# A change to a kernel

A Trainium2 kernel in raw Bass. Each change is traced through the code before it is run; then its result is given, and at the end why.

## The inputs

From the reference program:

~~~python
D_MODEL = 1024
BATCH = 1
SEQ = 128
DEPTH = 2
DEC_BATCH = 1
DEC_SEQ = 512
PAST_LEN = 128
GRID_W = 64
HEAD_DIM = 64
A_HEADS = 8
A_KV_HEADS = 2
B_HEADS = 8
NA_ROWS = 8
NA_COLS = 16
Q_BLOCK = 128
ROPE_THETA = 10000.0
D_INNER = 2 * D_MODEL
SSD_HEAD_DIM = 64
SSD_HEADS = D_INNER // SSD_HEAD_DIM
SSD_GROUPS = 4
SSD_STATE = 128
SSD_CONV = 5
SSD_CHUNK = 128
D_FF = 2816
N_MOD = 9
N_ATTN_LAYERS = (DEPTH + 1) // 2
N_SSD_LAYERS = DEPTH // 2
EPS = 1e-6
A_Q = A_HEADS * HEAD_DIM
A_KV = A_KV_HEADS * HEAD_DIM
B_W = B_HEADS * HEAD_DIM
ATTN_IN = A_Q + 2 * A_KV + 3 * B_W
ATTN_OUT = A_Q + B_W
SSD_BC = SSD_GROUPS * SSD_STATE
SSD_CONV_DIM = D_INNER + 2 * SSD_BC
SSD_IN = D_INNER + SSD_CONV_DIM + 2 * SSD_HEADS
kernel_name = "hybrid_flow_gqa_natten_ssd_macaron"
~~~

## The kernel

This version passes the check below. Parts that the changes do not touch are left out, as marked.

~~~python
import concourse.bass as bass
from concourse import mybir
from contextlib import ExitStack
import numpy as np
F32 = mybir.dt.float32
F32R = mybir.dt.float32r
ACT = mybir.ActivationFunctionType
ALU = mybir.AluOpType
AXX = mybir.AxisListType.X
D = 1024
KD = D // 128
CTX, LAT = 128, 512
T = CTX + LAT
C = T // 2
# ... lines 15 to 19 left out
NMOD = 9
MT = NMOD * KD
HEADS = 8
HD = 64
BLK = T // 128
ZT, XT, BCT = 16, 16, 8
FIRST_MODS = 16
# ... lines 27 to 53 left out
    units = []
# ... lines 55 to 67 left out
    at, freed, tenant, events = 0, {"dve": 0, "act": 0}, {}, 0
# ... lines 69 to 75 left out
        u.before = [tenant[b] for b in u.banks if b in tenant]
# ... lines 77 to 91 left out
class Steps:
    def __init__(self, eng, sem):
        self.eng, self.sem, self.n = eng, sem, 0
# ... lines 95 to 97 left out
    def wait(self):
        self.eng.wait_ge(self.sem, self.n)
# ... lines 100 to 113 left out
def attention_jobs():
# ... lines 115 to 117 left out
    jobs = [Job(i, *k) for i, k in enumerate(kinds)]
    n, tenant = 0, {}
    for job in jobs:
        job.g0 = n
        job.before = []
        for q in range(len(job.groups)):
            job.before.append(tenant.get(q))
# ... lines 125 to 128 left out
def build(nc, d, subs):
    phases = [p for s in subs for p in phases_of(s)]
    units = units_of(phases)
# ... lines 132 to 137 left out
    mod_at, t = {}, FIRST_MODS
    for u in units:
        if not u.place[0] and u.p.name in ("guA", "guB", "dnA"):
            mod_at[u.u] = list(range(t, min(2 * MT, t + (2 if u.p.name == "dnA" and u.p.s == 0 else 1))))
# ... lines 142 to 145 left out
    with ctx:
        def sb(name, shape, dt=F32):
            return ctx.enter_context(nc.sbuf_tensor(name, shape, dt))
        def sem(name):
            return ctx.enter_context(nc.semaphore(name))
# ... lines 151 to 157 left out
        nbuf = sb("nbuf", [128, 6 * C])
        dg = sb("dg", [128, 2, C])
        mod = sb("mod", [128, 2 * MT, 2])
        bmod = sb("bmod", [128, 2 * MT, 2])
        npre = sb("npre", [128, 6, KD, 2])
        npost = sb("npost", [128, 6, KD, 2])
        ga = sb("ga", [128, KD, 2])
# ... lines 165 to 169 left out
        mraw = sb("mraw", [128, 2, D])
        A0 = (nc.sbuf_base + 31) // 32 * 32
        area = sb("area", [128, (AREA + 32) // 4])
        def at(name, shape, off, dt=F32):
            return nc.alloc_sbuf_tensor_at(name, shape, dt, offset=A0 + off)
# ... lines 175 to 180 left out
        first_products = at("first_products", [128, D], 81920)
        sc = (at("sc0", [128, D], 2 * HB), at("sc1", [128, D], 89600))
        cst = sb("cst", [128, 3 * 128])
        gqk = sb("gqk", [128, 2])
        ident, hones, rotm = cst[:, 0:128], cst[:, 128:256], cst[:, 256:384]
# ... lines 186 to 193 left out
        sqb = at("sqb", [128, 2, T], 76288)
        rsb = at("rsb", [128, 2, T], 81408)
        ptr = (at("ptr", [128, 2 * T], 86528), nbuf[:, 0:2 * T])
        turned = at("turned", [128, LAT], 86528)
# ... lines 198 to 203 stand in the diff
        cv = at("cv", [128, 2, T + 4], 66624)
        yh = at("yh", [128, KD, T], 40960, F32R)
        yl = at("yl", [128, KD, T], 0, F32R)
        dtt = at("dtt", [128, BLK, 64], 83968)
# ... lines 208 to 216 left out
        mflat = mraw[:, :, :].rearrange("p a b -> p (a b)")
        tri = mflat[:, 1280:1792].rearrange("p (k l) -> p k l", k=4)
        neg, ex, up = at("neg", [128, T], 71776), at("ex", [128, T], 74336), at("up", [128, T], 76896)
        sp_max, sp_ln = nbuf[:, T:2 * T], nbuf[:, 2 * T:3 * T]
# ... lines 221 to 223 left out
        cols_d = nbuf[:, T:3 * T].rearrange("p (j r) -> p j r", j=BLK)
        hi_rows = nbuf[:, 0:T]
# ... lines 226 to 231 left out
        em = mraw
# ... lines 233 to 236 left out
        xtok = nbuf[:, 0:1024].rearrange("p (b c) -> p b c", b=2)
        ssq = nbuf[:, 1024:1024 + T]
# ... lines 239 to 242 left out
        sf = at_m("sf", [128, 2048], 0)
        sbw = at_m("sbw", [128, 4, 2048], 8192)
        ey = sb("ey", [128, 2, 3])
        st = sb("st", [128, 4, 4, 2])
        P = ctx.enter_context(nc.psum_tensor("P", [128, 8, 512], F32))
# ... lines 248 to 253 stand in the diff
        freed = {"dve": sem("freed_dve"), "act": sem("freed_act")}
        mod_mac = sem("mod_mac")
        consts = sem("consts")
        sc_in = sem("sc_in")
        silu_c = sem("silu_c")
        own = sem("own")
# ... lines 260 to 268 left out
        rb_ready = [sem("rb_ready0"), sem("rb_ready1")]
# ... lines 270 to 273 left out
        fac_ready = sem("fac_ready")
# ... lines 275 to 344 left out
        y_evac = sem("y_evac")
        y_done = sem("y_done")
        y_high = sem("y_high")
        y_split = sem("y_split")
# ... lines 349 to 354 stand in the diff
            return P[:, u.banks[0]:u.banks[0] + 2, 0:C] if len(u.hs) == 2 else P[:, u.banks[0], 0:C]
        def tokens(ap, u):
            return two(ap) if len(u.hs) == 2 else half(ap, u.hs[0])
        def half(ap, h):
# ... lines 359 to 381 left out
        PRE, POST = 0, 1
# ... lines 383 to 390 left out
        ADDED = {PRE: (2, 4, 6), POST: (1, 2, 3, 4, 5, 6)}
        DIRECT = {PRE: (1, 3, 5, 7), POST: (7,)}
# ... lines 393 to 396 left out
        def sq_slot(h, k):
            i = 3 * h + (1 + k % 2 if k else 0)
            return nbuf[:, C * i:C * i + C]
        SIDES = (((0, 0, CTX), (1, CTX, C)), ((1, C, T),))
        SHIFT = {s: MT * (s // 3) + 3 * KD * (s % 3) for s in range(6)}
        UPDATE = {0: {1: (0, 1), 2: (2, 3)}, 1: {1: (0,), 2: (1,), 3: (2,), 4: (3,)}}
# ... lines 403 to 408 stand in the diff
        PRE_SPREAD = {0: (4, 4), 1: (6, 5)}
        @block.sync
        def _(sp):
            def load_conditions():
# ... lines 413 to 432 stand in the diff
                                 (vc[:, :], d["vc"]), (trig[:, :, :], d["trig"])):
# ... lines 434 to 440 stand in the diff
                sp.wait_ge(unit_done, p.u0)
                sp.dma_start(sbw[:, 3, :], d["s0"][1]).then_inc(st_in, 16)
                sp.dma_start(sf[:, :], d["s0"][0]).then_inc(st_in, 16)
                sp.wait_ge(lo_done, p.u0 + 2)
                for b in range(4):
                    sp.wait_ge(z_out[b], 16 * len(z_units[b::4]))
                for i, (j, g) in enumerate(ITEMS):
                    if i >= 2:
                        sp.wait_ge(y_done, i - 1)
                    sp.dma_start(zin[:, i % 2, :, :], d["zspill"][4 * g:4 * g + 4][:, :, chunk(j)].rearrange("f p t -> p f t")).then_inc(z_back[i % 2], 16)
                    if 1 <= i <= GROUPS:
                        for w in range(2):
                            k = 2 * (i - 1) + w
                            sp.wait_ge(s_done, len(PREPASS) + k + 1)
                            sp.dma_start(d["s_ctx"][w][:, 512 * (i - 1):512 * i], so[:, k % 4, :]).then_inc(st_out[k % 4], 16)
                sp.wait_ge(y_done, len(ITEMS))
            mods_due = sorted(mod_at)
            for u in units:
                p = u.p
                if p.name == "aout" and u.u == p.u0 + 6:
                    sp.wait_ge(unit_done, p.u0 + 1)
# ... lines 462 to 468 stand in the diff
                    ssd_inputs(p)
                for v in mods_due:
                    if v + 2 == u.u:
                        for t in mod_at[v]:
                            load_mod(t)
            sp.wait_ge(x_ready[0], KD * (last_sub + 1))
            sp.dma_start(d["y"][:, :, 0:C], x[:, :, 0:C]).then_inc(out_sem, 16)
            sp.wait_ge(x_ready[1], KD * (last_sub + 1))
            sp.dma_start(d["y"][:, :, C:T], x[:, :, C:T]).then_inc(out_sem, 16)
            for b in range(4):
                sp.wait_ge(st_out[b], 32)
            sp.wait_ge(kv_out, 32)
            sp.wait_ge(out_sem, 32)
        @block.gpsimd
        def _(pool):
            G = nc.gpsimd
            def add_square(kind, s, h, k):
# ... lines 486 to 489 left out
                G.tensor_tensor(sq_slot(h, 0), sq_slot(h, 0), sq_slot(h, k), ALU.add).then_inc(ssq_add[h], 1)
# ... lines 491 to 500 left out
            def both(i, hf):
                pool.wait_ge(e_done, 4 * i + 2 * hf + 2)
                m = em[:, i % 2, 512 * hf:512 * hf + 512]
                G.tensor_tensor(m, m, eb, ALU.add).then_inc(em_add, 1)
            def offs(i):
                pool.wait_ge(offm_done, i - GROUPS + 1)
                G.tensor_tensor(toff[:, i % 2, 0:512], toff[:, i % 2, 0:512], toff[:, i % 2, 512:1024], ALU.add).then_inc(off_sum, 1)
            def squares(i):
                j, g = ITEMS[i]
                pool.wait_ge(g_sq, i + 1)
                own_pool(G.tensor_tensor(sq4[:, 0:256], sq4[:, 0:256], sq4[:, 256:512], ALU.add))
                own_pool.wait()
                if g == 0:
                    G.tensor_tensor(ssq[:, chunk(j)], sq4[:, 0:128], sq4[:, 128:256], ALU.add).then_inc(g_add, 1)
                else:
                    own_pool(G.tensor_tensor(sq4[:, 0:128], sq4[:, 0:128], sq4[:, 128:256], ALU.add))
                    own_pool.wait()
                    pool.wait_ge(g_add, i)
                    G.tensor_tensor(ssq[:, chunk(j)], ssq[:, chunk(j)], sq4[:, 0:128], ALU.add).then_inc(g_add, 1)
# ... lines 520 to 536 left out
            def window(s, place, s_next):
                where, i = place
                if where == "L0" and 2 <= i:
                    add_square(POST, s, 0, i - 1)
                if where == "L1" and 2 <= i:
                    add_square(POST, s, 1, i - 1)
                if where == "L1" and s_next is not None:
                    for k in SQUARES[0].get(i, ()):
                        if k in ADDED[PRE]:
                            add_square(PRE, s_next, 0, k)
            for h in range(2):
                for k in ADDED[PRE]:
                    add_square(PRE, 0, h, k)
            for u in units:
# ... lines 551 to 553 left out
                if u.place[0] == "F0" and s:
                    for k in SQUARES[1].get(u.place[1], ()):
                        if k in ADDED[PRE]:
                            add_square(PRE, s, 1, k)
# ... lines 558 to 560 left out
        def _(act):
            def high(u):
                act.wait_ge(arrived[u.u % 2], 16 * (u.u // 2 + 1))
                if u.u >= SPLITS:
                    act.wait_ge(unit_done, u.u - SPLITS + 1)
                n = u.p.nk * 128
                nc.scalar.copy(wh[:, u.u % SPLITS, 0:n], raw[:, u.u % 2, 0:n]).then_inc(hi_done, 1)
            def square(kind, s, h, k):
# ... lines 569 to 576 left out
                elif k - 2 in DIRECT[kind]:
                    act.wait_ge(sq_sum[h], direct_before(kind, s) + DIRECT[kind].index(k - 2) + 1)
                src = x if kind == PRE else ft
                nc.scalar.square(sq_slot(h, k), half(src[:, k, :], h)).then_inc(sq_done[h], 1)
            def post_factor(s, k):
                act.wait_ge(fac_ready, 2 * s + 2)
# ... lines 583 to 586 left out
            def root(kind, s, h):
                if kind == POST and s == 4:
                    act.wait_ge(g_var[h], 1)
                    nc.scalar.activation(r3[:, h, 0, :], r3[:, h, 1, :], ACT.Sqrt).then_inc(rt_done[h], 1)
                    return
                act.wait_ge(tot_done[h], norm_no(kind, s) + 1)
                act.wait_ge(consts, 1)
                nc.scalar.activation(r3[:, h, 0, :], norm_total(kind, s, h), ACT.Sqrt, bias=eps[:, 0:1], scale=1.0 / D).then_inc(rt_done[h], 1)
            def shifted(s, h, k):
                act.wait_ge(t_done[h], KD * s + k + 1)
                for c, t0, t1 in SIDES[h]:
                    ins = nc.scalar.activation(xh[:, k, t0:t1], ft[:, k, t0:t1], ACT.Identity, bias=mod[:, SHIFT[s] + k, c:c + 1])
                ins.then_inc(xh_done[h], 1)
# ... lines 600 to 633 left out
            def head_root(k):
# ... lines 635 to 638 left out
                nc.scalar.activation(two(r), P[:, 6:8, 0:C], ACT.Ln, bias=eps[:, 0:1], scale=1.0 / HD).then_inc(hq_log, 1)
                act.wait_ge(hq_log, k + 1)
                nc.scalar.activation(r, r, ACT.Exp, scale=-0.5).then_inc(hq_root, 1)
# ... lines 642 to 650 left out
            def exps(job):
# ... lines 652 to 655 left out
                for h in range(2):
                    nc.scalar.activation(pb[:, i % 2, h, 0:job.n], score(job)[:, h, :], ACT.Exp, bias=st[:, 1, q, h:h + 1],
                                         scale=1.0 if job.kind[0] == "n" else HD ** -0.5,
                                         accum_out=st[:, 2, q, h:h + 1]).then_inc(p_done, 1)
            def shares(job):
                i, q = job.i, job.i % 4
                act.wait_ge(rc_done, i - 15)
                for h in range(2):
                    p = pb[:, i % 2, h, 0:job.n]
                    nc.scalar.activation(p, p, ACT.Copy, scale=st[:, 3, q, h:h + 1]).then_inc(pn_done, 1)
            def turn(job):
# ... lines 667 to 669 left out
                for q, group in enumerate(job.groups):
# ... lines 671 to 721 left out
            def scan():
# ... lines 723 to 746 left out
                for i in range(-1, len(ITEMS)):
                    nxt = i + 1
                    if nxt < len(ITEMS):
                        act.wait_ge(x_tr, len(PREPASS) + nxt + 1)
                        if nxt >= 2:
                            act.wait_ge(diag_done, nxt - 1)
                            act.wait_ge(xw_done, max(n for n, x in enumerate(STATES) if n >= len(PREPASS) and x[0:2] <= ITEMS[nxt - 2]) + 1)
# ... lines 754 to 757 left out
                    if nxt < len(ITEMS):
                        exps(nxt, 1)
                        if ITEMS[nxt][1] == 0:
                            tokens_of(ITEMS[nxt][0])
# ... lines 762 to 780 stand in the diff
                    high(units[u.u + 2])
                where, i = u.place
                if p.name == "ain" and not where:
                    prepare(i - AHEAD)
                if where == "L0" and i:
                    post_square(s, 0, units[p.u0 + i - 1], i - 1)
# ... lines 787 to 792 stand in the diff
                if s == 2 and p.name == "guA" and u.u == p.u0 + 2 * AHEAD:
                    act.wait_ge(sc_in, 64)
                    for c in range(2):
                        nc.scalar.activation(sc[c][:, :], sc[c][:, :], ACT.Silu).then_inc(silu_c, 1)
                if p.name in ("guA", "guB") and u.n % 2 == 0:
# ... lines 798 to 800 left out
                    nc.scalar.activation(tokens(sg[:, u.event % 2, :], u), acc(u), ACT.Silu).then_inc(sg_done, 1)
                elif p.name == "sx":
# ... lines 803 to 813 left out
                    nc.scalar.activation(xs[:, n, 0:CTX], cv[:, b, 0:CTX], ACT.Silu)
                    nc.scalar.activation(xs[:, n, CTX:T], cv[:, b, CTX + 4:T + 4], ACT.Silu).then_inc(xs_done, 1)
                elif p.name in ("sz", "szB"):
# ... lines 817 to 824 left out
                    nc.scalar.activation(z, acc(u), ACT.Silu).then_inc(freed["act"], len(u.hs))
                    act.wait_ge(freed["act"], u.freed)
                    nc.scalar.activation(z, z, ACT.Copy, scale=gvec[:, n:n + 1]).then_inc(z_scaled, 1)
# ... lines 828 to 837 left out
            root(POST, last_sub, 1)
        @block.vector
        def _(dve):
# ... lines 841 to 844 left out
            def low(u):
                dve.wait_ge(arrived[u.u % 2], 16 * (u.u // 2 + 1))
                dve.wait_ge(hi_done, u.u + 1)
                n = u.p.nk * 128
                V.tensor_tensor(wl[:, u.u % SPLITS, 0:n], raw[:, u.u % 2, 0:n],
                                wh[:, u.u % SPLITS, 0:n].bitcast(F32), ALU.subtract).then_inc(lo_done, 1)
            def spread(kind, s, h):
                if kind == POST and s == 4:
                    dve.wait_ge(tot_done[h], norm_no(kind, s) + 1)
                    dve.wait_ge(g_eps, 1)
                    V.scalar_tensor_tensor(r3[:, h, 1, :], norm_total(kind, s, h), 1.0 / D, ey[:, h, :], ALU.mult, ALU.add).then_inc(g_var[h], 1)
                dve.wait_ge(rt_done[h], norm_no(kind, s) + 1)
                me(V.reciprocal(r3[:, h, 1, :], r3[:, h, 0, :]))
                me.wait()
                V.tensor_tensor(dg[:, h, 0:256].rearrange("p (b c) -> p b c", b=2), bc_mid(ident, 2), bc_last(r3[:, h, 1, 0:2], 128), ALU.mult)
                V.tensor_scalar(dg[:, h, 256:C], ident[:, 64:128], r3[:, h, 1, 2:3], None, ALU.mult).then_inc(dg_done[h], 1)
            def update(s, h, pair):
                dve.wait_ge(rb_ready[h], norm_no(POST, s) + 1)
                k = 2 * pair
                scale = norm_scale(POST, s, h)
                f2 = ft[:, k:k + 2, C * h:C * h + C]
                if h == 0:
                    dve.wait_ge(fac_done, KD * s + k + 2)
                    me(V.tensor_tensor(f2, f2, bc_mid(scale, 2), ALU.mult))
                else:
                    for j in (k, k + 1):
                        me(V.scalar_tensor_tensor(half(ft[:, j, :], h), half(ft[:, j, :], h), gp[:, j, 1:2], scale,
                                                  ALU.mult, ALU.mult))
                me.wait()
                x2 = x[:, k:k + 2, C * h:C * h + C]
                V.tensor_tensor(x2, x2, f2, ALU.add).then_inc(x_ready[h], 2)
            def normed(s, h, k):
                dve.wait_ge(rb_ready[h], norm_no(PRE, s) + 1)
                for c, t0, t1 in SIDES[h]:
                    ins = V.scalar_tensor_tensor(ft[:, k, t0:t1], x[:, k, t0:t1], ga[:, k, c:c + 1],
                                                 norm_scale(PRE, s, h)[:, t0 - C * h:t1 - C * h], ALU.mult, ALU.mult)
                ins.then_inc(t_done[h], 1)
            def lows(s, h, k):
                dve.wait_ge(xh_done[h], KD * s + k + 1)
                for c, t0, t1 in SIDES[h]:
                    ins = V.scalar_tensor_tensor(xl[:, k, t0:t1], ft[:, k, t0:t1], mod[:, SHIFT[s] + k, c:c + 1],
                                                 xh[:, k, t0:t1].bitcast(F32), ALU.add, ALU.subtract)
                ins.then_inc(xn_ready[h], 1)
            def window0(s, i):
                if i == 0:
                    spread(POST, s, 0)
                for pair in UPDATE[0].get(i, ()):
                    update(s, 0, pair)
                if s < last_sub:
                    if i == PRE_SCALE[0]:
                        spread(PRE, s + 1, 0)
                    for pair in NORMED[0].get(i, ()):
                        normed(s + 1, 0, 2 * pair)
                        normed(s + 1, 0, 2 * pair + 1)
                        if pair:
                            lows(s + 1, 0, 2 * pair - 2)
                            lows(s + 1, 0, 2 * pair - 1)
            def window1(s, i):
                if i == 0:
                    lows(s, 0, KD - 2)
                    lows(s, 0, KD - 1)
                    spread(POST, s - 1, 1)
                for pair in UPDATE[1].get(i, ()):
                    update(s - 1, 1, pair)
                if i == PRE_SCALE[1]:
                    spread(PRE, s, 1)
                for pair in NORMED[1].get(i, ()):
                    normed(s, 1, 2 * pair)
                    normed(s, 1, 2 * pair + 1)
                    if pair:
# ... lines 915 to 925 stand in the diff
            def head_norm(k):
                dve.wait_ge(attn_in, 16 * 4)
                dve.wait_ge(hq_root, k + 1)
                V.scalar_tensor_tensor(pt[:, k, :], pt[:, k, :], gqk[:, k // 4:k // 4 + 1], rsb[:, k % 2, :],
                                       ALU.mult, ALU.mult).then_inc(hq_norm, 1)
            def rope(k):
# ... lines 932 to 935 left out
                me.wait()
                dve.wait_ge(at_free, k + 1)
                V.tensor_tensor(pt[:, k, CTX:T], pt[:, k, CTX:T], turned[:, :], ALU.add).then_inc(roped, 1)
# ... lines 939 to 947 left out
            def front(job):
# ... lines 949 to 951 left out
                if job.kind == "nl":
# ... lines 953 to 955 left out
                    me(V.tensor_tensor(score(job)[:, :, 0:2 * WIN], score(job)[:, :, 0:2 * WIN], table, ALU.add))
                    me.wait()
                me(V.reduce_max(mx, score(job), AXX))
                me.wait()
                V.tensor_scalar(nm, mx, -1.0 if job.kind[0] == "n" else -HD ** -0.5, None, ALU.mult).then_inc(nm_done, 1)
            def shares(job):
# ... lines 962 to 968 left out
                me.wait()
# ... lines 970 to 972 left out
            def take(job):
                i = job.i
                o = P[:, out_bank(job), 0:128]
                if job.kind == "nl":
                    o = o.rearrange("p (c r) -> p r c", r=8)
                    hi, lo = [grid(m[:, job.to, CTX:T])[:, :, 16 * job.b:16 * job.b + 16] for m in (xh, xl)]
                else:
                    hi, lo = [queries(m[:, job.to, :], job) for m in (xh, xl)]
# ... lines 981 to 983 left out
                V.tensor_tensor(lo, o, hi.bitcast(F32), ALU.subtract).then_inc(o_done, 1)
# ... lines 985 to 993 left out
            def decays(m):
                if m == 0:
# ... lines 996 to 1000 left out
                    me.wait()
                    V.tensor_tensor(ng, ng, v, ALU.min).then_inc(sp_dve, 1)
                    dve.wait_ge(sp_act, 1)
                    V.tensor_scalar(u, e, 1.0, None, ALU.add).then_inc(sp_dve, 1)
                    dve.wait_ge(sp_dve, 2)
                    me(V.tensor_scalar(ng, u, -1.0, 1e-30, ALU.add, ALU.max))
                    me.wait()
                    me(V.tensor_scalar(v, ng, 1e-30, None, ALU.is_equal))
                    me(V.reciprocal(ng, ng))
                    me.wait()
                    dve.wait_ge(sp_act, 2)
                    me(V.tensor_tensor(ng, ng, ln, ALU.mult))
                    me.wait()
                    me(V.tensor_tensor(ng, ng, v, ALU.add))
                    me.wait()
                    me(V.tensor_tensor(ng, ng, e, ALU.mult))
                    me.wait()
                    me(V.tensor_tensor(v, ng, mx, ALU.add))
                    me.wait()
                    V.memset(tick[:, 0:1], 0.0).then_inc(sp_dve, 1)
                if m == 2:
                    dve.wait_ge(dt_tr, 1)
                    me(V.tensor_copy(dtt[:, :, :], P[:, 7, 0:320].rearrange("p (j h) -> p j h", j=BLK)))
                    me.wait()
# ... lines 1025 to 1029 left out
                    me.wait()
# ... lines 1031 to 1045 left out
                if m in (5, 6):
# ... lines 1047 to 1050 left out
                    me.wait()
                    me(V.scalar_tensor_tensor(rows, hi, kmask[:, 1:2], rows, ALU.mult, ALU.add))
                    me.wait()
                    me(V.tensor_scalar(lk[:, t, :], rows, kmask[:, 2:3], kmask[:, 3:4], ALU.mult, ALU.add))
                    me.wait()
                    V.tensor_scalar(rows, rows, kmask[:, 3:4], kmask[:, 2:3], ALU.mult, ALU.add).then_inc(rows_done, 1)
            def scan():
                heads = lambda ap: ap.rearrange("p (h q) -> p h q", h=GH)
                def weighted(n, src):
# ... lines 1060 to 1062 left out
                    V.tensor_tensor(heads(xw[:, n % 2, :]), heads(src), bc_last(wdt[:, w, j, GH * g:GH * g + GH], HD),
                                    ALU.mult).then_inc(xw_done, 1)
                def take(n):
# ... lines 1066 to 1075 left out
                    if w == 0:
                        src = dst = sf[:, cols]
                        bank = 7
                    else:
                        src, dst = sbw[:, j - 1, cols], sbw[:, j - 2, cols]
                        bank = 4 if n % 2 else 7
                    dve.wait_ge(s_done, n) if n else None
                    me(V.tensor_tensor(heads(dst), heads(src), decay, ALU.mult))
                    me.wait()
                    V.tensor_tensor(dst, dst, P[:, bank, :], ALU.add).then_inc(s_done, 1)
# ... lines 1086 to 1095 left out
                def products(i, hf):
# ... lines 1097 to 1101 left out
                def take_y(i):
                    j, g = ITEMS[i]
                    dve.wait_ge(diag_done, i + 1)
                    for q in range(4):
                        y = xs[:, 4 * g + q, chunk(j)]
                        ins = V.scalar_tensor_tensor(y, y, dvec[:, 4 * g + q:4 * g + q + 1], P[:, 6, 128 * q:128 * q + 128], ALU.mult, ALU.add)
# ... lines 1108 to 1112 left out
                def takes(i):
                    for n, x in enumerate(STATES):
# ... lines 1115 to 1118 left out
                for i in range(-1, len(ITEMS)):
# ... lines 1120 to 1122 left out
                    if nxt < len(ITEMS):
# ... lines 1124 to 1135 left out
                        products(nxt, 0)
                        for n, x in enumerate(STATES):
# ... lines 1138 to 1140 left out
                        products(nxt, 1)
# ... lines 1142 to 1150 left out
                        dve.wait_ge(y_split, f - KD + 1)
                    V.tensor_tensor(l[:, k, :], xs[:, f, :], h[:, k, :].bitcast(F32), ALU.subtract).then_inc(y_split, 1)
            def gated_floor():
                dve.wait_ge(g_tot, 1)
# ... lines 1155 to 1170 stand in the diff
                m0 = SHIFT[s] + 2 * KD
# ... lines 1172 to 1187 stand in the diff
                if where == "L0" and i == 0:
                    post_factor(s)
                    if s < last_sub:
                        pre_factor(s + 1)
                if where == "L1":
# ... lines 1193 to 1199 stand in the diff
                    low(units[u.u + 2])
                if p.name == "ain" and not where:
                    prepare(i - AHEAD)
                if p.name == "sx" and u.u == p.u0:
                    dve.wait_ge(ssd_in, 64)
                    me(V.memset(pad[:, :, :], 0.0))
                    me.wait()
# ... lines 1207 to 1210 left out
                if p.name in ("guA", "guB"):
                    if n % 2:
# ... lines 1213 to 1216 left out
                        t, hi, lo = tokens(ht[:, :], u), tokens(hh[:, m, :], u), tokens(hl[:, m, :], u)
# ... lines 1218 to 1221 left out
                        V.tensor_tensor(lo, t, hi.bitcast(F32), ALU.subtract).then_inc(h_ready, 1)
# ... lines 1223 to 1236 left out
                elif p.name in ("dnB", "soutB"):
                    V.tensor_tensor(tokens(ft[:, n, :], u), tokens(ft[:, n, :], u), acc(u), ALU.add).then_inc(freed["dve"], len(u.hs))
                elif p.name == "sx":
# ... lines 1240 to 1243 left out
                    for k in range(5):
                        src = pad[:, b, k:k + T + 4]
                        if k == 0:
                            V.tensor_scalar(cv[:, b, :], src, w[:, 0:1], w[:, 5:6], ALU.mult, ALU.add).then_inc(freed["dve"], 2)
                            dve.wait_ge(freed["dve"], u.freed)
                        else:
                            ins = V.scalar_tensor_tensor(cv[:, b, :], src, w[:, k:k + 1], cv[:, b, :], ALU.mult, ALU.add)
# ... lines 1251 to 1260 left out
                elif p.name == "sdt":
                    V.tensor_scalar(two(dtr[:, :]), acc(u), dtb, None, ALU.add).then_inc(freed["dve"], 2)
                if p.name == "soutA" and n == 2:
                    gated_floor()
                for t in mod_at.get(u.u, ()):
                    dve.wait_ge(silu_c, 2 if s < 2 else 4)
                    mod_tile(t)
                if p.name == "ain" and u.u == p.u1 - 1:
                    attention(p)
            spread(POST, last_sub, 1)
            for pair in range(KD // 2):
# ... lines 1272 to 1278 stand in the diff
                    ins = nc.tensor.matmul(norm_total(kind, s, h)[:, b:b + 1], sq_slot(h, k)[:, c0:c0 + 128], ones[:, 0:1],
                                           start=start and b == 0, stop=stop and b == 2)
                return ins
            def total(kind, s, h, k):
                first = k == DIRECT[kind][0]
# ... lines 1284 to 1291 left out
            def spread(kind, s, h):
                scale = norm_scale(kind, s, h)
                pe.wait_ge(dg_done[h], norm_no(kind, s) + 1)
                nc.tensor.matmul(scale, ones[:, :], dg[:, h, :], start=True, stop=True).then_inc(rb_ready[h], 1)
            def window0(s, place):
                if place == POST_TOTAL[0]:
                    total(POST, s, 0, KD - 1)
                if place == POST_SPREAD[0]:
                    spread(POST, s, 0)
                if s < last_sub:
                    if place in PRE_DIRECT[0]:
                        total(PRE, s + 1, 0, PRE_DIRECT[0][place])
                    if place == PRE_SPREAD[0]:
                        spread(PRE, s + 1, 0)
            def window1(s, place):
                if place == POST_TOTAL[1]:
                    total(POST, s - 1, 1, KD - 1)
                if place == POST_SPREAD[1]:
                    spread(POST, s - 1, 1)
                if place in PRE_DIRECT[1]:
                    total(PRE, s, 1, PRE_DIRECT[1][place])
                if place == PRE_SPREAD[1]:
                    spread(PRE, s, 1)
            def unit(u):
                p, s = u.p, u.p.s
                rh, rl = {"dnA": (hh, hl), "dnB": (hh, hl), "soutB": (yh, yl)}.get(p.name, (xh, xl))
# ... lines 1318 to 1320 left out
                for k in range(p.nk):
# ... lines 1322 to 1332 left out
                    for tenth in range(10):
                        if min(p.nk - 1, tenth * p.nk // 10) == k:
# ... lines 1335 to 1344 left out
                            if u.place[0] == "F0" and s:
                                window1(s, (u.place[1], tenth))
                    for w, m in ((wh, rh), (wh, rl), (wl, rh)):
                        for i, h in enumerate(u.hs):
# ... lines 1349 to 1353 left out
            def scores_of(job):
# ... lines 1355 to 1362 left out
                if job.kind in ("gc", "nc"):
                    for h, rows in enumerate(halves):
                        ins = nc.tensor.matmul(score(job)[:, h, :], queries(pt[rows, job.tq, :], job), pt[rows, job.tk, 0:CTX], start=True, stop=True)
                else:
                    n = LAT if job.kind == "gl" else 2 * WIN
                    for h, rows in enumerate(halves):
# ... lines 1369 to 1452 left out
            mm = nc.tensor.matmul
            def decays(place, s):
# ... lines 1455 to 1460 left out
                if place == (3, 0):
# ... lines 1462 to 1465 left out
                    mm(P[:, 7, 0:320], ones[:, :], da[:, :, :].rearrange("p j h -> p (j h)"), start=True, stop=True).then_inc(dec_sum, 1)
# ... lines 1467 to 1486 left out
            def scan(last):
# ... lines 1488 to 1498 left out
                def state(n, bank):
                    j, g, w = STATES[n]
                    pe.wait_ge(xw_done, n + 1)
                    mm(P[:, bank, :], btok[:, 128 * g:128 * g + 128], xw[:, n % 2, :], start=True, stop=True).then_inc(s_sum, 1)
# ... lines 1503 to 1517 left out
                def products(j):
                    if j:
                        pe.wait_ge(m_done, 2 * GROUPS * j)
                    for g in range(GROUPS):
                        ins = mm(P[:, 3, 128 * g:128 * g + 128], xs[:, XT + g, chunk(j)], xs[:, XT + 4 + g, chunk(j)], start=True, stop=True)
                    ins.then_inc(cb_done, 1)
                def segments(i, hf):
# ... lines 1525 to 1529 left out
                    for w in range(2):
                        r = 64 * (g % 2) + 32 * w
                        mm(P[:, w, :], lk[r:r + 32, t, chunk(j)], rk[t][r:r + 32, 512 * hf:512 * hf + 512], start=True, stop=False)
                    for w in range(2):
                        ins = mm(P[:, w, :].rearrange("p (h l) -> p h l", h=4), identr, bc_mid(tmaskr[:, w, :], 4),
                                 start=False, stop=True)
                    ins.then_inc(seg_done, 1)
                def states_of(i):
                    j, g = ITEMS[i]
                    for n, x in enumerate(STATES):
# ... lines 1540 to 1543 left out
                for i in range(-1, len(ITEMS)):
# ... lines 1545 to 1547 left out
                    if nxt < len(ITEMS):
# ... lines 1549 to 1554 left out
                        if g == 0:
                            products(j)
                        segments(nxt, 0)
                        if j:
# ... lines 1559 to 1565 left out
                            for w in range(2):
                                ins = mm(P[:, 4 + w, :], xs[:, XT + 4 + g, chunk(j)], (sf if w == 0 else sbw[:, j - 1, :])[:, 512 * g:512 * g + 512],
# ... lines 1568 to 1570 left out
                    if i >= 0:
# ... lines 1572 to 1580 left out
                        for q in range(4):
                            pair = [(P[64 * v:64 * v + 64, 6, 128 * q:128 * q + 128], 2 * q + v) for v in range(2)]
                            for out, h in pair:
                                ins = mm(out, xtok[:, i % 2, 64 * h:64 * h + 64], em[:, i % 2, 128 * h:128 * h + 128], start=True, stop=(j == 0))
                            if j:
                                for out, h in pair:
                                    ins = mm(out, toff[:, i % 2, 64 * h:64 * h + 64], ident, start=False, stop=True)
# ... lines 1588 to 1590 left out
                        pe.wait_ge(s_done, len(PREPASS) + sum(1 for x in STATES[len(PREPASS):] if x[0] < j))
                        turn_b(j, 7)
            def gated_totals():
                pe.wait_ge(g_add, len(ITEMS))
                for h in range(2):
# ... lines 1596 to 1607 stand in the diff
                if u.p.name == "sx" and u.u == u.p.u1 - 1:
                    scan(u)
            total(POST, last_sub, 1, KD - 1)
            spread(POST, last_sub, 1)
def constants():
    i = np.arange(128)
    rot = np.zeros((128, 128), np.float32)
# ... lines 1615 to 1618 left out
    return np.concatenate([np.eye(128), (i[:, None] // 64 == i[None] // 64), rot], 1).astype(np.float32)
def rotary_tables():
    t = np.arange(LAT, dtype=np.int32)
    inv = (1.0 / (np.float32(10000.0) ** (np.arange(16, dtype=np.float32) / np.float32(16)))).astype(np.float32)
    f = np.arange(128)
    pos = np.where((f[:, None] % 64) < 32, t[None] // 64, t[None] % 64).astype(np.float32)
    ang = (pos * inv[f % 16][:, None]).astype(np.float32)
    return np.stack([np.cos(ang), np.sin(ang)], 1).astype(np.float32)
def neighbourhood_tables(rpb):
    r, c = np.arange(8), np.arange(16)
    out = np.full((HEADS, 16, 8, 3, 32, 8), NEG, np.float32)
    for w, (q0, k0) in enumerate(((0, 0), (16, 8), (48, 32))):
        first = np.clip(q0 + c - 8, 0, 48)
# ... lines 1632 to 1637 left out
def kernel(**inp):
# ... lines 1639 to 1643 left out
    def put(name, a):
        a = np.ascontiguousarray(a)
        arrays[name + "_d"] = a
        d[name] = nc.dram_tensor(name + "_d", a.shape, F32, kind="ExternalInput").ap()
    I = {k: np.asarray(v) for k, v in inp.items()}
    def feat(a):
        return a.T.reshape(-1, 128, a.shape[0]).transpose(1, 0, 2)
    def units(w):
# ... lines 1652 to 1657 stand in the diff
    put("npre", two(I["norm_pre"].reshape(6, KD, 128).transpose(2, 0, 1)))
    put("npost", two(I["norm_post"].reshape(6, KD, 128).transpose(2, 0, 1)))
    put("wmod", I["w_mod"].transpose(0, 2, 1).reshape(2 * MT, 128, D))
    gu = [np.stack([units(I["ffn_w_gate"][l, f]), units(I["ffn_w_up"][l, f])], 1).reshape(2 * FFT, 128, D)
          for l in range(2) for f in range(2)]
    put("wgu", np.concatenate(gu))
    KA = HALF[0] * 128
    put("wdA", np.concatenate([units(I["ffn_w_down"][l, f][:KA]) for l in range(2) for f in range(2)]))
    put("wdB", np.concatenate([units(I["ffn_w_down"][l, f][KA:]) for l in range(2) for f in range(2)]))
    a_in, a_out = I["attn_w_in"][0], I["attn_w_out"][0]
    pair = lambda a: a.reshape(2, 4, HD, -1).transpose(1, 0, 2, 3).reshape(8 * HD, -1)
    put("ain", units(np.concatenate([pair(a_in[:, :512].T).T, a_in[:, 512:]], 1)))
    put("aout", units(np.concatenate([pair(a_out[:512]), a_out[512:]])))
    put("gqk", np.stack([np.tile(I["attn_q_norm"][0], 2), np.tile(I["attn_k_norm"][0], 2)], 1))
    put("kc", np.concatenate([I["cache_attn_k"].reshape(128, 128), I["cache_na_k"].reshape(128, 512)], 1).T.reshape(5, 128, 128).transpose(1, 0, 2))
    put("vc", np.concatenate([I["cache_attn_v"].reshape(128, 128), I["cache_na_v"].reshape(128, 512)], 1))
    put("cst", constants())
    put("trig", rotary_tables())
    put("bias", neighbourhood_tables(I["na_rpb"][0]))
    s_in, s_out, di = I["ssd_w_in"][0], I["ssd_w_out"][0], 128 * ZT
    cdim = 128 * (XT + BCT)
    put("sz", units(s_in[:, :di]))
    put("sx", units(s_in[:, di:di + cdim]))
    put("sdt", units(np.pad(s_in[:, di + cdim:], ((0, 0), (0, 64)))))
    put("soutA", units(s_out[:D]))
    put("soutB", units(s_out[D:]))
    conv = np.concatenate([I["ssd_conv_w"][0], I["ssd_conv_b"]])
    put("cw", conv.reshape(6, XT + BCT, 128).transpose(2, 1, 0))
    per_tile = lambda a: a.reshape(XT, 128).T
    put("svec", np.concatenate([per_tile(np.repeat(I["ssd_d"][0], HD)), per_tile(I["ssd_norm"][0]),
                                np.tile(I["ssd_a_log"][0].reshape(1, 64), (128, 1)),
                                np.pad(I["ssd_dt_bias"][0], (0, 64))[:, None]], 1))
    put("s0", np.stack([I[n].reshape(2048, 128).T for n in ("state_ssd_fwd", "state_ssd_bwd")]))
    i = np.arange(128)
    a, b = i[:, None], i[None]
    put("tri", np.stack([a <= b, a >= b, a > b, a < b], 1).astype(np.float32))
    kind = i // 8 % 4
    marks = np.stack([kind % 2, 1 - 2 * (kind % 2), kind // 2, 1 - kind // 2], 1)
    put("scst", np.concatenate([np.where(a <= b, 0, NEG), np.where(a >= b, 0, NEG), i[:, None] % 8 == np.arange(8)[None], marks], 1).astype(np.float32))
# ... lines 1697 to 1702 left out
    y = r["y_d"].transpose(1, 0, 2).reshape(D, T).T
# ... lines 1704 to 1709 left out
~~~

## The check

Each version is built for the chip and then run in the instruction-level simulator with its race detector on. The run must end, and the outputs must be finite and agree with the reference within bounds. A version can fail by a data race, a semaphore race, a deadlock, NaN or inf, wrong values, a read of memory that it has not written, or a refusal by the build. The simulator fills memory that was never written with NaN and refuses most reads of bytes that still belong to an earlier tile. The race detector takes semaphore waits and drains, with what follows from them, as order. Queue order serves between TensorE's matmuls and transposes, except in the row-tile case below; on another engine it does not order a compute instruction's write after an earlier compute instruction's read, whatever the distance. It also counts as data races, when nothing orders them, two engines on one PSUM bank and 32-partition quadrant, reads included; two matmuls from different row tiles of one tiling mode into one bank and quadrant; and two Pool instructions in which different Q7 cores both read or both write the same 16 partitions, the cores being counted from each operand's start partition. A wait on an engine's compute instruction covers its earlier compute instructions. Most reads of SBUF or PSUM bytes last written under another tensor's name are refused, padding included.

## Change 1, to the kernel above

~~~diff
--- before.py
+++ after.py
@@ -198,6 +198,9 @@
         tb = (mraw[:, :, :].rearrange("p a b -> p (a b)")[:, 0:6 * 256], at("tb", [128, 6 * 256], 35840))
         def at_m(name, shape, off, dt=F32):
             return nc.alloc_sbuf_tensor_at(name, shape, dt, offset=M0 + off)
+        wshift = at("wshift", [128, KD, D], 0)
+        wscale = at_m("wscale", [128, KD, D], 0)
+        condf = at("condf", [128, KD, 2], 60416)
         xs = at("xs", [128, XT + BCT, T], 0)
         zb = at("zb", [128, 4, T], 51200)
         pad = at("pad", [128, 2, T + 8], 61440)
@@ -248,6 +251,12 @@
         arrived = [sem("arrived0"), sem("arrived1")]
         marrived = [sem("marrived0"), sem("marrived1")]
         in_sem = sem("in_sem")
+        x_in = sem("x_in")
+        condf_in = sem("condf_in")
+        condf_done = sem("condf_done")
+        shift_in = [sem("shift_in%d" % t) for t in range(KD)]
+        scale_in = [sem("scale_in%d" % t) for t in range(KD)]
+        scale_sum = sem("scale_sum")
         hi_done = sem("hi_done")
         lo_done = sem("lo_done")
         unit_done = sem("unit_done")
@@ -349,6 +358,8 @@
         pool_own = sem("pool_own")
         out_sem = sem("out_sem")
         block = ctx.enter_context(nc.Block())
+        def made(t):
+            return 2 * (t if t <= KD else t - KD)
         def two(ap):
             return ap.rearrange("p (b c) -> p b c", b=2)
         def acc(u):
@@ -403,6 +414,7 @@
         SQUARES = {0: {2: (0, 1, 2, 3), 3: (4, 5, 6, 7)}, 1: {2: (0, 1), 3: (2, 3), 4: (4, 5), 5: (6, 7)}}
         PRE_SCALE = {0: 4, 1: 6}
         NORMED = {0: {4: (0,), 5: (1,), 6: (2,), 7: (3,)}, 1: {6: (0,), 7: (1,), 8: (2,), 9: (3,)}}
+        FIRST_NORMED = {2: (0,), 3: (1,), 4: (2,), 5: (3,)}
         POST_TOTAL = {0: (0, 4), 1: (0, 5)}
         POST_SPREAD = {0: (1, 0), 1: (1, 2)}
         PRE_DIRECT = {0: {(2, 9): 1, (3, 0): 3, (3, 6): 5, (3, 9): 7}, 1: {(3, 4): 1, (4, 4): 3, (5, 4): 5, (6, 0): 7}}
@@ -413,20 +425,33 @@
                 for c in range(2):
                     sp.dma_start(sc[c][:, :], d["cond"][c]).then_inc(sc_in, 16)
             def load_mod(t):
-                if t >= 2:
-                    sp.wait_ge(mod_mac, 2 * (t - 1))
+                if t >= FIRST_MODS + 2:
+                    sp.wait_ge(mod_mac, made(t - 1))
                 sp.dma_start(mraw[:, t % 2, :], d["wmod"][t]).then_inc(marrived[t % 2], 16)
-            load_conditions()
-            for t in range(FIRST_MODS):
-                if t == 2:
-                    for dst, src in ((bmod[:, :, :], d["bmod"]), (npre[:, :, :, :], d["npre"]),
-                                     (npost[:, :, :, :], d["npost"]), (cst[:, :], d["cst"]), (x[:, :, :], d["x"])):
-                        sp.dma_start(dst, src).then_inc(in_sem, 16)
-                load_mod(t)
             def load_unit(u):
                 if u.u >= 2:
                     sp.wait_ge(lo_done, u.u - 1)
                 sp.dma_start(raw[:, u.u % 2, 0:u.p.nk * 128], d[u.p.w][u.p.w0 + u.n]).then_inc(arrived[u.u % 2], 16)
+            def load_shift(t):
+                sp.dma_start(wshift[:, t, :], d["wmod"][t]).then_inc(shift_in[t], 16)
+            def load_scale(t):
+                sp.dma_start(wscale[:, t, :], d["wscale"][t]).then_inc(scale_in[t], 16)
+            sp.dma_start(condf[:, :, :], d["condf"]).then_inc(condf_in, 16)
+            load_conditions()
+            load_shift(0)
+            load_scale(0)
+            load_shift(1)
+            for dst, src in ((bmod[:, :, :], d["bmod"]), (npre[:, :, :, :], d["npre"]),
+                             (npost[:, :, :, :], d["npost"]), (cst[:, :], d["cst"])):
+                sp.dma_start(dst, src).then_inc(in_sem, 16)
+            sp.dma_start(x[:, :, :], d["x"]).then_inc(x_in, 16)
+            for t in range(1, KD):
+                load_scale(t)
+                if t + 1 < KD:
+                    load_shift(t + 1)
+                if t == KD - 3:
+                    load_unit(units[0])
+            load_unit(units[1])
             def attention_inputs(p):
                 sp.wait_ge(unit_done, p.u0)
                 for dst, src in ((gqk[:, :], d["gqk"]), (kc[:, :, :], d["kc"]),
@@ -434,7 +459,7 @@
                     sp.dma_start(dst, src).then_inc(attn_in, 16)
             def ssd_inputs(p):
                 sp.wait_ge(unit_done, p.u0)
-                sp.wait_ge(mod_mac, 4 * MT)
+                sp.wait_ge(mod_mac, made(2 * MT))
                 for dst, src in ((tri[:, :, :], d["tri"]), (cw[:, :, :], d["cw"]), (svec[:, :], d["svec"]), (scst[:, :], d["scst"])):
                     sp.dma_start(dst, src).then_inc(ssd_in, 16)
             def ssd_states(p):
@@ -462,7 +487,8 @@
                     load_conditions()
                 if p.name == "soutA" and u.u == p.u0 + 2:
                     ssd_states(p)
-                load_unit(u)
+                if u.u >= 2:
+                    load_unit(u)
                 if p.name == "ain" and u.u == p.u0 + 8:
                     attention_inputs(p)
                 if p.name == "sz" and u.u == p.u0 + 2:
@@ -762,19 +788,22 @@
                 square_y(len(ITEMS) - 1)
                 for f in range(ZT):
                     nc.scalar.copy((xh if f < KD else yh)[:, f % KD, :], xs[:, f, :]).then_inc(y_high, 1)
+            act.wait_ge(condf_in, 16)
+            nc.scalar.activation(condf[:, :, :], condf[:, :, :], ACT.Silu).then_inc(condf_done, 1)
             act.wait_ge(sc_in, 32)
             for c in range(2):
                 nc.scalar.activation(sc[c][:, :], sc[c][:, :], ACT.Silu).then_inc(silu_c, 1)
-            act.wait_ge(in_sem, 16 * 5)
+            act.wait_ge(x_in, 16)
             for h in range(2):
                 for k in range(KD):
                     square(PRE, 0, h, k)
-                root(PRE, 0, h)
+            root(PRE, 0, 0)
             high(units[0])
-            high(units[1])
-            for h in range(2):
-                for k in range(KD):
-                    shifted(0, h, k)
+            for k in range(KD):
+                if k == KD // 2:
+                    high(units[1])
+                shifted(0, 0, k)
+            root(PRE, 0, 1)
             for u in units:
                 p, s = u.p, u.p.s
                 if u.u + 2 < len(units):
@@ -787,6 +816,10 @@
                     post_factor(s, i - 1)
                 if where == "L1":
                     window0(s, i, (p.name, s))
+                if where == "F0" and not s:
+                    for pair in FIRST_NORMED.get(i, ()):
+                        for k in (2 * pair, 2 * pair + 1):
+                            shifted(0, 1, k)
                 if where == "F0" and s:
                     last = phases_of(s - 1)[-1].name
                     window1(s, i, (last, s - 1))
@@ -915,11 +948,14 @@
                         lows(s, 1, 2 * pair - 2)
                         lows(s, 1, 2 * pair - 1)
             def mod_tile(t):
-                dve.wait_ge(marrived[t % 2], 16 * (t // 2 + 1))
+                if t < KD:
+                    dve.wait_ge(shift_in[t], 16)
+                else:
+                    dve.wait_ge(marrived[t % 2], 16 * ((t - FIRST_MODS) // 2 + 1))
                 if t:
-                    dve.wait_ge(mod_mac, 2 * t)
-                w = mraw[:, t % 2, :]
-                products = first_products[:, :] if t < FIRST_MODS else nbuf[:, 0:D]
+                    dve.wait_ge(mod_mac, made(t))
+                w = wshift[:, t, :] if t < KD else mraw[:, t % 2, :]
+                products = first_products[:, :] if t < KD else nbuf[:, 0:D]
                 for c in range(2):
                     V.scalar_tensor_tensor(products if c == 0 else w, w, 1.0, sc[c][:, :], ALU.mult, ALU.mult,
                                            accum_out=mod[:, t, c:c + 1]).then_inc(mod_mac, 1)
@@ -1155,16 +1191,25 @@
                 V.tensor_scalar(ey[:, :, :], P[:, 7, 0:6].rearrange("p (h b) -> p h b", h=2), EPS / (128 * ZT), EPS * EPS,
                                 ALU.mult, ALU.add).then_inc(g_eps, 1)
             dve.wait_ge(silu_c, 2)
-            for t in range(FIRST_MODS):
+            for t in range(KD):
                 mod_tile(t)
-            dve.wait_ge(in_sem, 16 * 5)
+                if t == KD - 2:
+                    dve.wait_ge(in_sem, 16 * 4)
+                    spread(PRE, 0, 0)
+            dve.wait_ge(x_in, 16)
             def with_bias(lo, n):
-                dve.wait_ge(mod_mac, 2 * (lo + n))
+                dve.wait_ge(mod_mac, made(lo + n))
                 me(V.tensor_tensor(mod[:, lo:lo + n, :], mod[:, lo:lo + n, :], bmod[:, lo:lo + n, :], ALU.add))
                 me.wait()
             def pre_factor(s):
                 m0 = SHIFT[s]
-                with_bias(m0, 2 * KD)
+                if s:
+                    with_bias(m0, 2 * KD)
+                else:
+                    with_bias(0, KD)
+                    dve.wait_ge(scale_sum, 1)
+                    me(V.tensor_tensor(mod[:, KD:2 * KD, :], P[:, 5, 0:2 * KD].rearrange("p (t c) -> p t c", c=2), bmod[:, KD:2 * KD, :], ALU.add))
+                    me.wait()
                 V.scalar_tensor_tensor(ga[:, :, :], mod[:, m0 + KD:m0 + 2 * KD, :], 1.0, npre[:, s, :, :],
                                        ALU.add, ALU.mult).then_inc(fac_ready, 1)
             def post_factor(s):
@@ -1172,16 +1217,17 @@
                 with_bias(m0, KD)
                 V.scalar_tensor_tensor(gp[:, :, :], mod[:, m0:m0 + KD, :], 1.0 if s % 3 == 1 else 0.5, npost[:, s, :, :],
                                        ALU.mult, ALU.mult).then_inc(fac_ready, 1)
+            low(units[0])
             pre_factor(0)
-            low(units[0])
-            low(units[1])
-            for h in range(2):
-                spread(PRE, 0, h)
-                for k in range(KD):
-                    normed(0, h, k)
-                    if k:
-                        lows(0, h, k - 1)
-                lows(0, h, KD - 1)
+            dve.wait_ge(fac_ready, 1)
+            for k in range(KD):
+                normed(0, 0, k)
+                if k:
+                    lows(0, 0, k - 1)
+                if k == KD - 2:
+                    low(units[1])
+            lows(0, 0, KD - 1)
+            spread(PRE, 0, 1)
             for u in units:
                 p, s, n = u.p, u.p.s, u.n
                 where, i = u.place
@@ -1193,7 +1239,14 @@
                     window0(s, i)
                 if where == "F0" and s:
                     window1(s, i)
-                if where == "F1" and i == 0 and s:
+                if where == "F0" and not s:
+                    for pair in FIRST_NORMED.get(i, ()):
+                        normed(0, 1, 2 * pair)
+                        normed(0, 1, 2 * pair + 1)
+                        if pair:
+                            lows(0, 1, 2 * pair - 2)
+                            lows(0, 1, 2 * pair - 1)
+                if where == "F1" and i == 0:
                     lows(s, 1, KD - 2)
                     lows(s, 1, KD - 1)
                 if u.u + 2 < len(units):
@@ -1272,7 +1325,6 @@
                 update(last_sub, 1, pair)
         @block.tensor
         def _(pe):
-            pe.wait_ge(in_sem, 16 * 5)
             pe.wait_ge(consts, 1)
             def sq_total(kind, s, h, k, start, stop):
                 for b, c0 in enumerate((0, 128, 192)):
@@ -1596,12 +1648,25 @@
                     for b, c0 in enumerate((0, 128, 192)):
                         ins = mm(P[:, 7, 3 * h + b:3 * h + b + 1], ssq[:, C * h + c0:C * h + c0 + 128], ones[:, 0:1], start=True, stop=True)
                 ins.then_inc(g_tot, 1)
+            def scale(t):
+                pe.wait_ge(scale_in[t], 16)
+                for k in range(KD):
+                    ins = mm(P[:, 5, 2 * t:2 * t + 2], wscale[:, t, 128 * k:128 * k + 128], condf[:, k, :],
+                             start=(t == 0 and k == 0), stop=(t == KD - 1 and k == KD - 1))
+                if t == KD - 1:
+                    ins.then_inc(scale_sum, 1)
+            pe.wait_ge(condf_done, 1)
+            scale(0)
             for h in range(2):
-                for k in DIRECT[PRE]:
+                for n, k in enumerate(DIRECT[PRE]):
                     total(PRE, 0, h, k)
-            for h in range(2):
-                spread(PRE, 0, h)
+                    if n < 3:
+                        scale(1 + 3 * h + n)
+            spread(PRE, 0, 0)
+            scale(KD - 1)
             for u in units:
+                if u.u == 2:
+                    spread(PRE, 0, 1)
                 unit(u)
                 if u.p.name == "ain" and u.u == u.p.u1 - 1:
                     attention(u.p)
@@ -1652,6 +1717,8 @@
         K, N = w.shape
         return w.reshape(K // 128, 128, N // 128, 128).transpose(2, 1, 0, 3).reshape(N // 128, 128, K)
     put("x", feat(np.concatenate([I["x_prompt"][0], I["x_sample"][0]])))
+    put("condf", feat(np.stack([I["c_ctx"], I["c"][0]])))
+    put("wscale", units(I["w_mod"][0][:, D:2 * D]))
     put("cond", np.repeat(np.stack([I["c_ctx"], I["c"][0]])[:, None], 128, 1))
     two = lambda a: np.repeat(a[..., None], 2, axis=-1)
     put("bmod", two(I["b_mod"].reshape(2 * MT, 128).T))
~~~

### Trace

1. Hunks in order.
 - Tensors: `wshift` (area 0..32768), `wscale` (M0+0..32768), `condf` (area 60416..60480).
 - Semaphores: `x_in`, `condf_in`, `condf_done`, `shift_in[8]`, `scale_in[8]`, `scale_sum`.
 - `made(t)` and `FIRST_NORMED`.
 - SP: new load order, `load_mod` wait, `made(2 * MT)`, units 0 and 1 loaded in the prologue.
 - ACT: Silu of `condf`, `x_in`, reordered roots, highs and shifts, half 1 shifted in F0.
 - DVE: `mod_tile` sources and waits, eight tiles in the prologue, `pre_factor(0)` reading PSUM bank 5, half 1 norm in F0.
 - PE: `in_sem` wait removed, `scale(t)` matmuls into bank 5, `spread(PRE, 0, 1)` before unit 2.
 - Host: `condf`, `wscale`.

2. Do the `mod_mac` counts agree? Prologue tiles 0..7 give 16 increments. Tile 16 waits `made(16)` = 16. Tile 17 waits 18. `post_factor(0)` calls `with_bias(16, 8)` and waits `made(24)` = 32, which is 16 tiles times 2. The last value is `made(144)` = 272 = 2·136. Tile 7 waits `made(7)` = 14. All agree.

3. Loads into `mraw`: `load_mod(16)` and `(17)` wait for nothing, and no earlier tile now uses `mraw`. `load_mod(18)` waits `made(17)` = 18, the total after tile 16, the last user of slot 0. The arrival waits are 16 for tiles 16 and 17, and 32 for 18. Each `shift_in[t]` and `scale_in[t]` has one DMA and a wait for 16, so no partial DMA increments can mix.

4. `in_sem` now has four DMAs, and DVE waits for 64 before `spread(PRE, 0, 0)` reads `ident` and before any use of `bmod` or `npre`. `x` has its own semaphore. ACT waits 16 on it before squaring, Pool works on squares, and DVE waits before `normed`. PE lost its wait, but its prologue reads `ones`, squares and `dg`; `ones` has `consts`, and `dg_done` follows DVE's `in_sem` wait and so covers `cst`. Any user of `in_sem` in left-out lines is not visible.

5. Is the matrix product right? `units` gives `wscale[t][p, 128k+m] = W[128k+p, D+128t+m]`. `condf[p,k,c]` is feature 128k+p of condition c, Silu'd before `condf_done`. The matmul yields m by c at columns 2t..2t+1 of bank 5. Operands are SBUF fp32 and the output is PSUM fp32. `start` is set only for t=0, k=0. It clears the bank's bits in all four quadrants, so tiles 1..7 overwrite at k=0 and then add, as the Trainium skill's PSUM page states for `has_written`. Columns 0..15 rearrange to `(t c)` as DVE reads them. This needs no other `start` in bank 5 between `scale(0)` and `scale(7)`; the interleaved `total` writes to `norm_total`, whose bank is in left-out lines.

6. DVE reads bank 5 after `scale_sum` = 1, attached to the last matmul. Can a unit write bank 5 before that read? Unit 0 needs normalised half 0, which follows `pre_factor(0)` through `t_done`, `xh_done` and `xn_ready`. `fac_ready` orders the reads before, and PE's printed path has no earlier use. The exact unit wait is left out.

7. `wscale` at M0 shares bytes with `sf` and `sbw`. M0 is defined in left-out lines. If it lies under `xh`, `xl` or `ft`, the first writers are `shifted(0,0,0)`, `lows` or `normed`, all after the `scale_sum` wait, and so after every matmul reading `wscale`. If it lay under `raw` or `wh`, the early unit load would collide; nothing printed shows that.

8. `wshift` occupies 0..32768. Tile t reads slot t and its c=1 instruction overwrites it. Later writers there (gated hidden tiles) come after `with_bias(0, KD)` waits 16. `sc0` ends at 2·HB+4096. If HB is 28160, `condf` at 60416 begins exactly there, but HB is not printed. The condition data is read by PE only until `scale_sum`. `first_products` is at 81920..86016, clear of `sc1` at 89600.

9. Deadlock in the prologue? ACT does squares, root(0), high(0), shifted k=0..3, high(1), shifted 4..7, root(1). DVE does tiles 0..6, spread(0), tile 7, low(0), factor, then normed and lows. At k=4, `lows(0,0,3)` needs `xh_done` 4, given before high(1). At k=5, `lows(0,0,4)` needs shifted 4, after high(1), which needs only the DMA of unit 1; SP issues that with no wait. `low(units[1])` at k=6 finds `hi_done` 2. DVE then waits for root(1), which needs only `tot_done[1]`. The chain is acyclic.

10. Half 1 in F0: DVE `spread(PRE, 0, 1)` precedes its unit loop, and PE issues its spread before unit 2. At i=2, `normed(0,1,0..1)` then has `rb_ready[1]`. ACT shifts k=0,1 at i=2; DVE lows 0,1 at i=3, lows 2,3 at i=4, lows 4,5 at i=5, and lows 6,7 at F1 i=0. All eight `xn_ready[1]` increments occur, before the first F1 evacuation, the same order as the other sublayers. ACT's `high` comes before its shifts and needs older units only.

11. A moved order is `root(PRE, 0, 0)`, now after the half 1 squares. Formerly `sq_done[1]` came after that root, so PE could not start half 1's total during ACT's read. Now it can. If `norm_total` of both halves shares one bank, ACT's read and PE's write are a bank conflict.

12. What is known of those banks? In the earlier code, ACT's root of half 1 was unordered with PE's spread of half 0, so total(PRE,1) and scale(PRE,0) lie in different banks. That fits a bank per half (6+h for PRE), which makes step 11 safe, and also one bank for totals, which makes it a race. `norm_total(kind, s, h)` takes the half as an argument, but its body is left out. A wait inside `total` is also possible in the left-out lines.

13. With a bank per half, `root(PRE, 0, 1)` reads half 1's bank after `shifted(0,0,7)`, and PE next writes it only after `dg_done[1]`, which follows `rt_done[1]`. The half 0 scale is read only by `normed(0,0,k)`. No conflict remains.

14. Weighing: counts, layouts, waits and schedules close on printed lines. The riskiest access is ACT's read of half 0's total beside PE's half 1 total; next comes the placement of `wscale` and bank 5. For `wscale` and bank 5, `dve.wait_ge(scale_sum, 1)` closes the printed part. No printed line proves a fault, so a pass is forecast, with a PSUM bank race as the main alternative.

Verdict before the run: it passes the check (chance of passing: 66 in 100).

### Result

The version passed the check. It also gave the right result on a Trainium2 chip.

## Why change 1 passed

A near version failed with a data race:

~~~text
RaceCondition: Single-core race (core 0)
READ(ga) without proper synchronization with prior op WRITE(ga) which is DVE instruction #25, but this READ is only synchronized with DVE instructions through #24.
Prior Instruction I-5862 : DVE TensorScalarPtr wait:S[own]>=3 out=[dt.float32@ga_set:[[16, 128], [1, 16]]] in=[dt.float32@mod_set+16:[[288, 128], [1, 16]], 1, dt.float32@npre_set:[[96, 128], [1, 16]]] op0=AluOpType.add reverse0=False op1=AluOpType.mult reverse1=False apply_transpose=False is_tensor_scalar_addr=False is_scalar_tensor_tensor=True is_tensor_tensor_scan=False negate_second_output=False  update:S[fac_ready]++1
[cut]
~~~

From that version to this one:

~~~diff
--- before.py
+++ after.py
@@ -1220,4 +1220,5 @@
             low(units[0])
             pre_factor(0)
+            dve.wait_ge(fac_ready, 1)
             for k in range(KD):
                 normed(0, 0, k)
~~~

The easiest break is a read after write on VectorE itself. `pre_factor(0)` ends by writing `ga` with `.then_inc(fac_ready, 1)`. The next DVE instruction, in `normed(0, 0, 0)`, takes `ga[:, k, c:c + 1]` as its scalar.

Before the change, `spread(PRE, 0, h)` stood between them. Its `me(V.reciprocal(...))` and `me.wait()` followed the `ga` write, and a wait on a later compute instruction covers the engine's earlier compute instructions. The change moves half 0's spread ahead, after tile `KD - 2`. Then the wait on `rb_ready[0]` inside `normed` leads back only to the earlier `dg` write, not to `ga`.

The line `dve.wait_ge(fac_ready, 1)` restores the order. Without it, the near version raced: READ(ga) against DVE instruction #25, I-5862, which updates `fac_ready`, with order known only through #24. #24 is likely the `mod` add closed by `me.wait()`; I-5862 waits for `own` at 3.

The message and the check's rule decide this. The Trainium skill's VectorE page agrees: the DRAIN does not make a same-engine read safe, and a scalar operand was measured stale. The near version on a chip: not run.

The trace in hindsight. The forecast was right, but no step tested the deciding place. Step 9 passes over it as "factor, then normed", and step 6's `fac_ready` concerns bank 5, not `ga`.

Step 12 is false: "ACT's root of half 1 was unordered with PE's spread of half 0". In the old code DVE ran `low(units[0])` before that spread. It waits for `hi_done` 1, which ACT gave after both roots, so they were ordered and nothing follows about banks.

Step 9 is incomplete in "needs only `tot_done[1]`": `root` also waits for `consts` 1, but `root(PRE, 0, 0)` has already passed that wait on the same queue, so the deadlock argument stands.

The counts 16, 18, 32 and 272 hold. Steps 4 to 8 and 11 to 13 lean on left-out lines (`M0`, `HB`, `norm_total`, other `in_sem` users). The passing check settles the doubts about bank sharing and overlap for the checker; the chip run shows only a right result.

To carry over. When a block that contains an own-engine wait is moved ahead of a VectorE write, check what still orders that write before its next VectorE reader, above all when it is read as a per-partition scalar. A wait that leads back to an earlier instruction of the same engine does not cover it.
